# Output-projection section: normalised rows moved into the gate buffer, with new waits for reloading the residual tiles

A Trainium2 kernel in raw Bass, reviewed for correctness before it was run.

## The reference

~~~python
import math
import jax
import jax.numpy as jnp
from jax import lax
import numpy as np
D_MODEL = 1024
BATCH = 1
SEQ = 1024
DEPTH = 1
GRID_W = 64
CTX_LEN = 256
MIX_WIDTH = D_MODEL
ATTN_WIDTH = D_MODEL // 2
HEAD_DIM = 64
N_Q_HEADS = ATTN_WIDTH // HEAD_DIM
N_KV_HEADS = 2
GQA_GROUP = N_Q_HEADS // N_KV_HEADS
WINDOW = 128
BLOCK = 128
CONV_WIDTH_CH = MIX_WIDTH - ATTN_WIDTH
CONV_KERNEL = 31
FFN_HIDDEN = 2816
FFN_CONV = 3
ROPE_BASE = 10000.0
ROPE_AXIS_DIM = HEAD_DIM // 2
NORM_EPS = 1e-6
NEG_INF = -1e30
Q_COLS = N_Q_HEADS * HEAD_DIM
KV_COLS = N_KV_HEADS * HEAD_DIM
GLU_COLS = 2 * CONV_WIDTH_CH
IN_COLS = Q_COLS + 2 * KV_COLS + GLU_COLS
kernel_name = "hybrid_window_gqa_conformer_convffn_dit_layer"
def rms_norm(x, w):
    xf = x.astype(jnp.float32)
    y = xf * lax.rsqrt(jnp.mean(xf * xf, axis=-1, keepdims=True) + NORM_EPS)
    return (y * w.astype(jnp.float32)).astype(x.dtype)
def layer_norm(x, w, b):
    xf = x.astype(jnp.float32)
    mu = jnp.mean(xf, axis=-1, keepdims=True)
    var = jnp.mean(jnp.square(xf - mu), axis=-1, keepdims=True)
    y = (xf - mu) * lax.rsqrt(var + NORM_EPS)
    return (y * w.astype(jnp.float32) + b.astype(jnp.float32)).astype(x.dtype)
def modulate(h, shift, scale):
    return h * (1 + scale) + shift
def depthwise_conv(u, w, b):
    width = w.shape[0]
    pad = (width - 1) // 2
    y = lax.conv_general_dilated(
        u, w[:, None, :].astype(u.dtype), window_strides=(1,),
        padding=[(pad, pad)], dimension_numbers=("NWC", "WIO", "NWC"),
        feature_group_count=u.shape[-1])
    return y + b.astype(u.dtype)
def axial_rope_tables(row, col):
    inv = ROPE_BASE ** (-jnp.arange(0, ROPE_AXIS_DIM, 2, dtype=jnp.float32) / ROPE_AXIS_DIM)
    ang_r = row.astype(jnp.float32)[:, None] * inv
    ang_c = col.astype(jnp.float32)[:, None] * inv
    ang = jnp.concatenate([ang_r, ang_r, ang_c, ang_c], axis=-1)
    return jnp.cos(ang), jnp.sin(ang)
def rotate_half(u):
    u1, u2 = jnp.split(u, 2, axis=-1)
    return jnp.concatenate([-u2, u1], axis=-1)
def apply_axial_rope(x, cos, sin):
    s, hd = cos.shape
    shape = (s,) + (1,) * (x.ndim - 3) + (hd,)
    cos = cos.reshape(shape).astype(x.dtype)
    sin = sin.reshape(shape).astype(x.dtype)
    xr, xc = jnp.split(x, 2, axis=-1)
    rotated = jnp.concatenate([rotate_half(xr), rotate_half(xc)], axis=-1)
    return x * cos + rotated * sin
def windowed_gqa_with_context(q, k, v, k_ctx, v_ctx, sink):
    b, s = q.shape[0], q.shape[1]
    nb = s // BLOCK
    n_ctx = k_ctx.shape[1]
    scale = 1.0 / math.sqrt(HEAD_DIM)
    k_pad = jnp.pad(k, ((0, 0), (BLOCK, BLOCK), (0, 0), (0, 0)))
    v_pad = jnp.pad(v, ((0, 0), (BLOCK, BLOCK), (0, 0), (0, 0)))
    q_blocks = jnp.moveaxis(q.reshape(b, nb, BLOCK, N_KV_HEADS, GQA_GROUP, HEAD_DIM), 1, 0)
    offs_q = jnp.arange(BLOCK)
    offs_k = jnp.arange(3 * BLOCK)
    sink_col = jnp.broadcast_to(sink.astype(jnp.float32)[None, :, :, None, None],
                                (b, N_KV_HEADS, GQA_GROUP, BLOCK, 1))
    def one_block(args):
        i, qb = args
        kb = lax.dynamic_slice_in_dim(k_pad, i * BLOCK, 3 * BLOCK, axis=1)
        vb = lax.dynamic_slice_in_dim(v_pad, i * BLOCK, 3 * BLOCK, axis=1)
        qpos = i * BLOCK + offs_q
        kpos = (i - 1) * BLOCK + offs_k
        valid = ((jnp.abs(qpos[:, None] - kpos[None, :]) <= WINDOW)
                 & (kpos[None, :] >= 0) & (kpos[None, :] < s))
        s_loc = jnp.einsum("bqhgd,bkhd->bhgqk", qb, kb).astype(jnp.float32) * scale
        s_loc = jnp.where(valid, s_loc, NEG_INF)
        s_ctx = jnp.einsum("bqhgd,bkhd->bhgqk", qb, k_ctx).astype(jnp.float32) * scale
        p = jax.nn.softmax(jnp.concatenate([sink_col, s_ctx, s_loc], axis=-1), axis=-1)
        p = p.astype(v.dtype)
        o = (jnp.einsum("bhgqk,bkhd->bqhgd", p[..., 1:1 + n_ctx], v_ctx)
             + jnp.einsum("bhgqk,bkhd->bqhgd", p[..., 1 + n_ctx:], vb))
        return o
    out = lax.map(one_block, (jnp.arange(nb), q_blocks))
    return jnp.moveaxis(out, 0, 1).reshape(b, s, N_KV_HEADS * GQA_GROUP * HEAD_DIM)
def setup_inputs(seed: int = 0) -> dict:
    key = jax.random.key(seed)
    ks = jax.random.split(key, 24)
    f32 = jnp.float32
    def nrm(k, shape, scale):
        return jax.random.normal(k, shape, f32) * scale
    L = DEPTH
    return {
        "x": nrm(ks[0], (BATCH, SEQ, D_MODEL), 1.0),
        "c": nrm(ks[1], (BATCH, D_MODEL), 1.0),
        "ctx": nrm(ks[2], (BATCH, CTX_LEN, D_MODEL), 1.0),
        "c_ctx": nrm(ks[3], (D_MODEL,), 1.0),
        "w_mod": nrm(ks[4], (L, D_MODEL, 6 * D_MODEL), 0.5 * D_MODEL ** -0.5),
        "b_mod": nrm(ks[5], (L, 6 * D_MODEL), 0.02),
        "norm_mix_w": 1.0 + nrm(ks[6], (L, D_MODEL), 0.02),
        "w_in": nrm(ks[7], (L, D_MODEL, IN_COLS), D_MODEL ** -0.5),
        "q_norm_w": 1.0 + nrm(ks[8], (L, HEAD_DIM), 0.02),
        "k_norm_w": 1.0 + nrm(ks[9], (L, HEAD_DIM), 0.02),
        "sink_logit": nrm(ks[10], (L, N_Q_HEADS), 0.5),
        "conv_w": nrm(ks[11], (L, CONV_KERNEL, CONV_WIDTH_CH), CONV_KERNEL ** -0.5),
        "conv_b": nrm(ks[12], (L, CONV_WIDTH_CH), 0.02),
        "conv_norm_w": 1.0 + nrm(ks[13], (L, CONV_WIDTH_CH), 0.02),
        "conv_norm_b": nrm(ks[14], (L, CONV_WIDTH_CH), 0.02),
        "w_out": nrm(ks[15], (L, MIX_WIDTH, D_MODEL), MIX_WIDTH ** -0.5),
        "norm_ffn_w": 1.0 + nrm(ks[16], (L, D_MODEL), 0.02),
        "w_up": nrm(ks[17], (L, D_MODEL, 2 * FFN_HIDDEN), D_MODEL ** -0.5),
        "ffn_conv_w": nrm(ks[18], (L, FFN_CONV, 2 * FFN_HIDDEN), FFN_CONV ** -0.5),
        "ffn_conv_b": nrm(ks[19], (L, 2 * FFN_HIDDEN), 0.02),
        "w_down": nrm(ks[20], (L, FFN_HIDDEN, D_MODEL), FFN_HIDDEN ** -0.5),
    }
def reference(x, c, ctx, c_ctx, w_mod, b_mod, norm_mix_w, w_in, q_norm_w, k_norm_w,
              sink_logit, conv_w, conv_b, conv_norm_w, conv_norm_b, w_out,
              norm_ffn_w, w_up, ffn_conv_w, ffn_conv_b, w_down):
    b, s, d = x.shape
    rows = s // GRID_W
    row = jnp.broadcast_to(jnp.arange(rows)[:, None], (rows, GRID_W)).reshape(s)
    col = jnp.broadcast_to(jnp.arange(GRID_W)[None, :], (rows, GRID_W)).reshape(s)
    cos, sin = axial_rope_tables(row, col)
    for l in range(DEPTH):
        mod = jax.nn.silu(c) @ w_mod[l] + b_mod[l]
        sh1, sc1, g1, sh2, sc2, g2 = [m[:, None, :] for m in jnp.split(mod, 6, axis=-1)]
        mod_ctx = jax.nn.silu(c_ctx) @ w_mod[l] + b_mod[l]
        sh1c, sc1c = mod_ctx[:d], mod_ctx[d:2 * d]
        h = modulate(rms_norm(x, norm_mix_w[l]), sh1, sc1)
        hc = modulate(rms_norm(ctx, norm_mix_w[l]), sh1c, sc1c)
        proj = h @ w_in[l]
        q = proj[..., :Q_COLS].reshape(b, s, N_KV_HEADS, GQA_GROUP, HEAD_DIM)
        k = proj[..., Q_COLS:Q_COLS + KV_COLS].reshape(b, s, N_KV_HEADS, HEAD_DIM)
        v = proj[..., Q_COLS + KV_COLS:Q_COLS + 2 * KV_COLS].reshape(b, s, N_KV_HEADS, HEAD_DIM)
        glu_in = proj[..., Q_COLS + 2 * KV_COLS:]
        kv_ctx = hc @ w_in[l][:, Q_COLS:Q_COLS + 2 * KV_COLS]
        n_ctx = ctx.shape[1]
        k_ctx = rms_norm(kv_ctx[..., :KV_COLS].reshape(b, n_ctx, N_KV_HEADS, HEAD_DIM), k_norm_w[l])
        v_ctx = kv_ctx[..., KV_COLS:].reshape(b, n_ctx, N_KV_HEADS, HEAD_DIM)
        q = apply_axial_rope(rms_norm(q, q_norm_w[l]), cos, sin)
        k = apply_axial_rope(rms_norm(k, k_norm_w[l]), cos, sin)
        sink = sink_logit[l].reshape(N_KV_HEADS, GQA_GROUP)
        attn_out = windowed_gqa_with_context(q, k, v, k_ctx, v_ctx, sink)
        ga, gb = jnp.split(glu_in, 2, axis=-1)
        u = ga * jax.nn.sigmoid(gb)
        u = depthwise_conv(u, conv_w[l], conv_b[l])
        u = jax.nn.silu(layer_norm(u, conv_norm_w[l], conv_norm_b[l]))
        mix = jnp.concatenate([attn_out, u], axis=-1) @ w_out[l]
        x = x + g1 * mix
        h2 = modulate(rms_norm(x, norm_ffn_w[l]), sh2, sc2)
        up = depthwise_conv(h2 @ w_up[l], ffn_conv_w[l], ffn_conv_b[l])
        gate, val = jnp.split(up, 2, axis=-1)
        x = x + g2 * ((jax.nn.silu(gate) * val) @ w_down[l])
    return x
_drawn_inputs = setup_inputs
def setup_inputs(seed=0):
    import zlib
    import numpy as np
    out = dict(_drawn_inputs(seed))
    spreads = {}
    factors = {'ctx': 4.848,
     'b_mod': 2.882,
     'norm_mix_w': 8.0,
     'q_norm_w': 8.0,
     'k_norm_w': 8.0,
     'sink_logit': 8.0,
     'conv_b': 21.568,
     'conv_norm_w': 31.651,
     'conv_norm_b': 31.278,
     'norm_ffn_w': 8.0,
     'ffn_conv_b': 8.0}
    for name, (base, spread) in spreads.items():
        noise = np.random.default_rng([zlib.crc32(name.encode()), seed]).standard_normal(out[name].shape)
        drawn = base * np.exp(spread * noise) if base else spread * noise
        out[name] = jnp.asarray(drawn.astype(out[name].dtype))
    for name, factor in factors.items():
        out[name] = (out[name] * factor).astype(out[name].dtype)
    return out
~~~

## The kernel before

This version passed the check below.

Parts that the change does not touch are left out, as marked.

~~~python
import math
from contextlib import ExitStack
import concourse.bass as bass
from concourse import mybir
F32 = mybir.dt.float32
F32R = mybir.dt.float32r
ALU = mybir.AluOpType
ACT = mybir.ActivationFunctionType
AX = mybir.AxisListType
P = 128
D = 1024
T = 1024
CTX = 256
KT = D // P
TT = T // P
CT = CTX // P
HALF = 512
HD = 64
NH = 8
NG = 2
GQ = NH // NG
QC = NH * HD
KVC = 2 * NG * HD
QKV = QC + KVC
CC = 512
CTL = CC // P
TAPS = 31
PAD = TAPS // 2
FF = 2816
FT = FF // P
EPS = 1e-6
SCALE = 1.0 / math.sqrt(HD)
MASKED = -1e30
KEYS = CTX + T
C_C, C_CTX, C_NMIX, C_NFFN, C_BMOD = 0, 8, 16, 24, 32
C_CONVB, C_CNW, C_CNB = 80, 84, 88
N_A = 92
C_FB, C_FW0 = N_A, N_A + FT * 2
C_FW1, C_FW2 = N_A + FT * 4, N_A + FT * 6
C_CONVW = N_A + FT * 8
N_COLS = C_CONVW + CTL * TAPS
# ... lines 42 to 46 left out
def build(nc, x, c, ctx, c_ctx, w_mod, b_mod, norm_mix_w, w_in, q_norm_w, k_norm_w, sink_logit,
# ... lines 48 to 50 left out
    with es:
        mem = Memory(nc, 16512)
        at = mem.at
        ps = es.enter_context(nc.psum_tensor("ps", [P, 8, HALF], F32))
        x1_dram = nc.dram_tensor("x1_scratch", (T, D), F32, kind="Internal").ap()
        def sem(name):
            return es.enter_context(nc.semaphore(name))
# ... lines 58 to 61 left out
        dn_in = [sem("dn_in0"), sem("dn_in1")]
        ident = at(0, "ident", [P, P])
        identr = at(0.5, "identr", [P, P], F32R)
        ones = at(1, "ones", [P, P])
# ... lines 66 to 84 left out
        ss2 = scal[:, 108:116]
        rs2 = scal[:, 116:124]
        ffcur = [scal[:, 128:136], scal[:, 136:144]]
        msq = at(16.75, "msq", [P, TT + CT, NH + NG])
# ... lines 89 to 101 left out
        UW = T + 2 * PAD
# ... lines 103 to 113 left out
        POOL_CT = 1
        DVE_CT = [ct for ct in range(CTL) if ct != POOL_CT]
        NGL = 2 * CTL
        cs = at(109, "cs", [P, 2, TT, HD])
        sqj = at(113, "sqj", [P, 2, NH + NG, HD])
        with ExitStack() as s1:
            sem1 = lambda n: s1.enter_context(nc.semaphore(n))
# ... lines 121 to 141 left out
            BATCHES = [(0, 4), (4, TT), (TT, TT + CT)]
            NXB = 3
# ... lines 144 to 175 left out
            def _(pool):
                pool.memset(ident[:], 0.0).then_inc(const_step, 1)
                pool.memset(maskf[:], 0.0).then_inc(const_step, 1)
                pool.memset(ones[:], 1.0).then_inc(const_done, 1)
                pool.memset(meanw[:], 1.0 / CC).then_inc(const_done, 1)
                pool.wait_ge(const_step, 2)
                pool.affine_select(out=ident[:], in_=ident[:], compare_op=ALU.not_equal, fill=1.0, base=0,
                                   pattern=[[-1, P]], channel_multiplier=1).then_inc(const_done, 1)
                pool.affine_select(out=maskf[:, 0, :], in_=maskf[:, 0, :], compare_op=ALU.is_ge, fill=MASKED,
# ... lines 185 to 187 left out
                pool.wait_ge(const_done, 3)
                pool.tensor_copy(identr[:], ident[:]).then_inc(const_done, 1)
                pool.wait_ge(const_step, 4)
                pool.tensor_copy(mask_prev[:], maskf[:, 0, :]).then_inc(const_done, 1)
# ... lines 192 to 212 left out
            def _(pe):
                pe.wait_ge(const_done, 3)
                pe.wait_ge(c_in, 32)
                pe.transpose(ps[:, 7, 0:2 * KT], cvecs[0:2 * KT, :], ident[0:2 * KT, 0:2 * KT]).then_inc(vecT, 1)
                def vectors():
                    pe.wait_ge(silu_done, 2)
                    pe.wait_ge(vec_in, vec_total)
                    off = 2 * KT
                    for v, n in enumerate((N_A - 2 * KT, 4 * FT, 4 * FT, TAPS * CTL)):
                        last = pe.transpose(ps[:, 7, off:off + n], vecs[0:n, v, :], ident[0:n, 0:n])
                        off += n
                    last.then_inc(vecT, 1)
                def x_item(n):
# ... lines 226 to 230 left out
                    for t in range(4):
                        last = pe.transpose(ps[:, x_bank(n), t * P:(t + 1) * P], xs[:, 4 * hh + t, k * P:(k + 1) * P], ident[:])
                    last.then_inc(xT, 1)
                def ctx_item(n):
# ... lines 235 to 237 left out
                    for kk in range(2):
                        for t in range(CT):
                            k = 2 * (n - 2 * KT) + kk
                            last = pe.transpose(ps[:, x_bank(n), (2 * kk + t) * P:(2 * kk + t + 1) * P],
                                                cx[:, t, k * P:(k + 1) * P], ident[:])
                    last.then_inc(xT, 1)
                def mod_item(k):
# ... lines 245 to 263 left out
                for j in range(2 * KT):
                    last = pe.transpose(ps[:, 7, 2 * j:2 * j + 2], mrow[:, j * P:(j + 1) * P], ident[0:2, 0:2])
                last.then_inc(mod_T, 1)
                for n in range(NGL):
# ... lines 268 to 388 left out
            def _(dve):
                def norms(r):
# ... lines 391 to 396 left out
                    for t in range(t0, t1):
                        v = xs[:, t, :] if t < TT else cx[:, t - TT, :]
                        dve.tensor_scalar(v, v, rst[:, t:t + 1], None, ALU.mult).then_inc(xn_done, 1)
                def split_glu(n):
                    dve.wait_ge(gw_hi, n + 1)
# ... lines 402 to 452 left out
                dve.wait_ge(row_in, 48)
                dve.tensor_scalar(sinks[:, 1, :], sinks[:, 0, :], -1.0, None, ALU.mult).then_inc(ffs_done, 1)
                norms(2)
                split_glu(1)
# ... lines 457 to 479 left out
        NK = CT + TT
# ... lines 481 to 492 left out
        with ExitStack() as s3:
            sem3 = lambda n: s3.enter_context(nc.semaphore(n))
# ... lines 495 to 619 left out
        SW = CTX + 3 * P
        NGRP = 2 * TT
        NPT = 3
        NW = 4
# ... lines 624 to 637 left out
        SECTIONS = [(2, g1b), (3, shift2), (4, scale2), (5, g2b)]
        NMOD = len(SECTIONS) * KT
        with ExitStack() as s4:
            sem4 = lambda n: s4.enter_context(nc.semaphore(n))
# ... lines 642 to 693 left out
            def _(pe):
# ... lines 695 to 717 left out
                def turn(n, j):
# ... lines 719 to 723 left out
                    for hl in range(GQ):
                        last = pe.transpose(ps[:, 4 + it % 2, hl * P:(hl + 1) * P], pbuf[n % 2][:, hl, j * P:(j + 1) * P], ident[:])
                    last.then_inc(pt_T, 1)
                def values(n, j):
# ... lines 728 to 736 left out
                def turn_outputs(n):
                    pe.wait_ge(on_done, n + 1)
                    bank_read(n + 1)
                    for r in range(2):
                        last = pe.transpose(ps[:, 7, r * P:(r + 1) * P], on[:, r * P:(r + 1) * P], ident[:])
                    last.then_inc(oT, 1)
                def mean_of(buf, hh, signal):
# ... lines 744 to 800 left out
                    act.activation(pbuf[n % 2][:, hl, 0:w], score_ap(hh, w), ACT.Exp, scale=SCALE,
                                   bias=st[n % 2][:, 1, hl:hl + 1], accum_out=st[n % 2][:, 2, hl:hl + 1]).then_inc(exp_done, 1)
                def output_high(n):
                    i, g = divmod(n, NG)
                    act.wait_ge(oT, n + 1)
                    act.activation(hx[:, 2 * g:2 * g + 2, 0, i * P:(i + 1) * P],
                                   ps[:, 7, 0:2 * P].rearrange("p (r q) -> p r q", r=2), ACT.Copy).then_inc(o_hi, 1)
                def beside(n):
                    if n in (0, 1):
                        hh = n
                        for ct in range(CTL):
                            act.wait_ge(cent, CTL * hh + ct + 1)
                            act.activation(sqc[:, ct, half(hh)], cacc[:, ct, half(hh)], ACT.Square).then_inc(sq5, 1)
                    elif n == 4:
                        act.wait_ge(eps_done, 2)
                        act.activation(rstd[:], rstd[:], ACT.Sqrt).then_inc(sqrt5, 1)
                for hl in range(GQ):
                    exps(0, hl)
                for n in range(NGRP):
                    i, g, kts = head_steps(n)
                    act.wait_ge(arg_done, n + 1)
                    act.activation(st[n % 2][:, 3, :], st[n % 2][:, 3, :], ACT.Exp).then_inc(sexp_done, 1)
                    for j in range(len(kts)):
                        it = first_item[n] + j
                        act.wait_ge(pt_T, it + 1)
                        if it >= NPT:
                            act.wait_ge(pv_mm, it - NPT + 1)
                        act.activation(pt[:, it % NPT, :], ps[:, 4 + it % 2, :], ACT.Copy).then_inc(pt_out, 1)
                        if n + 1 < NGRP and j < GQ:
                            exps(n + 1, j)
                        if j == 3 and n:
                            output_high(n - 1)
                    beside(n)
                act.wait_ge(var_mm, 2)
                for ct in range(CTL):
                    act.wait_ge(scaled, CTL)
                    act.activation(cacc[:, ct, :], cacc[:, ct, :], ACT.Silu, scale=cols[:, C_CNW + ct:C_CNW + ct + 1],
                                   bias=cols[:, C_CNB + ct:C_CNB + ct + 1]).then_inc(silu5, 1)
                output_high(NGRP - 1)
                for ct in range(CTL):
                    act.wait_ge(silu5, ct + 1)
                    act.activation(hx[:, CTL + ct, 0, :], cacc[:, ct, :], ACT.Copy).then_inc(u_hi, 1)
                    r, hh = divmod(ct, 2)
                    act.wait_ge(row_mm, 4)
                    act.activation((g1b, g2b)[r][:, half(hh)], ps[:, 2 * r + hh, :], ACT.Copy).then_inc(row_out, 1)
            @block.vector
            def _(dve):
                def maxima(n, hl):
                    hh = GQ * n + hl
                    w = P * len(key_tiles(n // NG))
                    s = st[n % 2]
                    dve.wait_ge(qk_mm, hh + 1)
                    dve.reduce_max(s[:, 0, hl:hl + 1], score_ap(hh, w), axis=AX.X).then_inc(max_done, 1)
                    dve.wait_ge(max_done, hh + 1)
                    h = GQ * (n % NG) + hl
                    dve.tensor_scalar(s[:, 1, hl:hl + 1], s[:, 0, hl:hl + 1], -SCALE, sinks[:, 1, h:h + 1],
                                      ALU.mult, ALU.min).then_inc(negm_done, 1)
                def output_low(n):
                    i, g = divmod(n, NG)
                    dve.wait_ge(o_hi, n + 1)
                    dve.tensor_tensor(out=hx[:, 2 * g:2 * g + 2, 1, i * P:(i + 1) * P],
                                      in0=ps[:, 7, 0:2 * P].rearrange("p (r q) -> p r q", r=2),
                                      in1=f(hx[:, 2 * g:2 * g + 2, 0, i * P:(i + 1) * P]), op=ALU.subtract).then_inc(o_lo, 1)
                def beside(n):
                    if n in (0, 1):
                        hh = n
                        dve.wait_ge(mean_mm, n + 1)
                        for ct in range(CTL):
                            dve.tensor_tensor(out=cacc[:, ct, half(hh)], in0=cacc[:, ct, half(hh)], in1=ps[:, 7, :],
                                              op=ALU.subtract).then_inc(cent, 1)
                    elif n in (2, 3):
                        hh = n - 2
                        dve.wait_ge(var_mm, n - 1)
                        dve.tensor_scalar(rstd[:, half(hh)], ps[:, 7, :], EPS, None, ALU.add).then_inc(eps_done, 1)
                    elif n in (5, 6, 7, 8):
                        q = slice((n - 5) * CTX, (n - 4) * CTX)
                        if n == 5:
                            dve.wait_ge(sqrt5, 1)
                        dve.reciprocal(rstd[:, q], rstd[:, q]).then_inc(rec5, 1)
                for hl in range(GQ):
                    maxima(0, hl)
                for n in range(NGRP):
                    i, g, kts = head_steps(n)
                    s = st[n % 2]
                    dve.wait_ge(negm_done, GQ * (n + 1))
                    dve.tensor_tensor(out=s[:, 3, :], in0=sinks[:, 0, GQ * g:GQ * (g + 1)], in1=s[:, 1, :], op=ALU.add).then_inc(arg_done, 1)
                    for j in range(len(kts)):
                        if n + 1 < NGRP and j < GQ:
                            maxima(n + 1, j)
                        if j == 2:
                            beside(n)
                        if j == 3 and n:
                            output_low(n - 1)
                    dve.wait_ge(sexp_done, n + 1)
                    dve.wait_ge(exp_done, GQ * (n + 1))
                    dve.tensor_tensor(out=s[:, 2, :], in0=s[:, 2, :], in1=s[:, 3, :], op=ALU.add).then_inc(den_done, 1)
                    dve.wait_ge(den_done, n + 1)
                    dve.reciprocal(s[:, 2, :], s[:, 2, :]).then_inc(rec_done, 1)
                    dve.wait_ge(rec_done, n + 1)
                    dve.wait_ge(pv_mm, first_item[n + 1])
                    if n:
                        dve.wait_ge(oT, n)
                    dve.tensor_tensor(out=on[:].rearrange("p (h d) -> p h d", h=GQ),
                                      in0=ps[:, 6, 0:GQ * HD].rearrange("p (h d) -> p h d", h=GQ),
                                      in1=s[:, 2, :].unsqueeze(2).to_broadcast([P, GQ, HD]), op=ALU.mult).then_inc(on_done, 1)
                dve.wait_ge(col_mm, 1)
                dve.tensor_tensor(out=mod2, in0=ps[:, 4, 0:2 * KT], in1=cols[:, C_BMOD + 3 * KT:C_BMOD + 5 * KT], op=ALU.add).then_inc(col_add, 1)
                dve.wait_ge(col_add, 1)
                dve.scalar_tensor_tensor(out=A2, in0=mod2[:, KT:], scalar=1.0, in1=cols[:, C_NFFN:C_NFFN + KT],
                                         op0=ALU.add, op1=ALU.mult).then_inc(a2_done, 1)
                output_low(NGRP - 1)
                for ct in range(CTL):
                    dve.wait_ge(u_hi, ct + 1)
                    dve.tensor_tensor(out=hx[:, CTL + ct, 1, :], in0=cacc[:, ct, :], in1=f(hx[:, CTL + ct, 0, :]), op=ALU.subtract).then_inc(u_lo, 1)
        NXT = 4
        woh = at(51, "woh", [P, KT, D], F32R)
        wol = at(83, "wol", [P, KT, D], F32R)
        xt = at(34.75, "xt", [P, NXT, D])
        hm = at(18, "hm", [P, 2, KT, P])
        gm = at(26, "gm", [P, 2, D])
        uph = at(115, "uph", [P, 2, KT, P], F32R)
        upl = at(123, "upl", [P, 2, KT, P], F32R)
        up_raw = at(131, "up_raw", [P, 2, KT, P])
        wup = w_up[0].rearrange("(k p) n -> p k n", p=P)
        def up_half(pe, g, bank, hh):
            o, c_ = ps[:, bank, :], slice(hh * HALF, (hh + 1) * HALF)
            for k in range(KT):
                pe.matmul(o, uph[:, g, k, :], hx[:, k, 0, c_], start=(k == 0), stop=False)
                pe.matmul(o, uph[:, g, k, :], hx[:, k, 1, c_], start=False, stop=False)
                last = pe.matmul(o, upl[:, g, k, :], hx[:, k, 0, c_], start=False, stop=(k == KT - 1))
            return last
        def up_split_high(act, g):
            act.activation(uph[:, g], up_raw[:, g], ACT.Copy).then_inc(up_hi, 1)
        def up_split_low(dve, g):
            dve.tensor_tensor(out=upl[:, g], in0=up_raw[:, g], in1=f(uph[:, g]), op=ALU.subtract).then_inc(up_lo, 1)
        SPLIT_T = 5
        with ExitStack() as s5:
            sem5 = lambda n: s5.enter_context(nc.semaphore(n))
            wo_hi, wo_lo, xt_in = sem5("wo_hi"), sem5("wo_lo"), [sem5(f"xt_in{i}") for i in range(NXT)]
            wo_mm, gated, x1_done, x1_out = sem5("wo_mm"), sem5("gated"), sem5("x1_done"), sem5("x1_out")
            ssq, ms5, sq2, r5, xn5, xT5, mod5, h2_hi, h2_lo = (
                sem5(n) for n in ("ssq", "ms5", "sq2", "r5", "xn5", "xT5", "mod5", "h2_hi", "h2_lo"))
            block = s5.enter_context(nc.Block())
            @block.sync
            def _(sp):
                for k in range(4, KT):
                    sp.wait_ge(wo_lo, k - 3)
                    sp.dma_start(wo_raw[:, k % 4, :], w_out[0, k * P:(k + 1) * P, :]).then_inc(wo_in[k % 4], 16)
                for t in range(TT):
                    if t >= NXT:
                        sp.wait_ge(xT5, t - NXT + 1)
                    sp.dma_start(xt[:, t % NXT, :], x[0, t * P:(t + 1) * P, :]).then_inc(xt_in[t % NXT], 16)
                for g in range(2):
                    sp.dma_start(up_raw[:, g], wup[:, :, g * FF:g * FF + P]).then_inc(up_in[g], 16)
            @block.gpsimd
            def _(pool):
                for t in range(TT):
                    pool.wait_ge(x1_done, t + 1)
                    pool.dma_start(x1_dram[t * P:(t + 1) * P, :], xt[:, t % NXT, :]).then_inc(x1_out, 16)
                pool.wait_ge(x1_out, 16 * TT)
            @block.tensor
            def _(pe):
                def project(t, k):
                    b = 4 + 2 * (t % 2)
                    if k == 0 and t >= 2:
                        pe.wait_ge(gated, t - 1)
                    for v in range(2):
                        a = hx[:, k, v, t * P:(t + 1) * P]
                        for lo in range(2 - v):
                            for hh in range(2):
                                last = pe.matmul(ps[:, b + hh, :], a, (woh, wol)[lo][:, k, hh * HALF:(hh + 1) * HALF],
                                                 start=(k == 0 and v == 0 and lo == 0), stop=(k == KT - 1 and v == 1))
                    if k == KT - 1:
                        last.then_inc(wo_mm, 1)
                def turn(t):
                    b = 2 * (t % 2)
                    pe.wait_ge(xn5, t + 1)
                    if t >= 2:
                        pe.wait_ge(mod5, t - 1)
                    for k in range(KT):
                        last = pe.transpose(ps[:, b + k // 4, (k % 4) * P:(k % 4 + 1) * P], xt[:, t % NXT, k * P:(k + 1) * P], ident[:])
                    last.then_inc(xT5, 1)
                for k in range(KT):
                    pe.wait_ge(wo_lo, k + 1)
                    for t in range(2):
                        project(t, k)
                for t in range(2, TT):
                    for k in range(KT):
                        project(t, k)
                        if t == 2 and k == 3:
                            turn(0)
                        if k == 5:
                            turn(t - 1)
                pe.wait_ge(h2_lo, TT // 2)
                pe.wait_ge(up_lo, 1)
                up_half(pe, 0, 4, 0)
                turn(TT - 1)
                pe.wait_ge(up_lo, 2)
                pe.wait_ge(gated, TT)
                up_half(pe, 1, 6, 0)
            @block.scalar
            def _(act):
                for k in range(KT):
                    act.wait_ge(wo_in[k % 4], 16 * (k // 4 + 1))
                    act.activation(woh[:, k, :], wo_raw[:, k % 4, :], ACT.Copy).then_inc(wo_hi, 1)
                def square(t):
                    act.wait_ge(x1_done, t + 1)
                    if t >= 2:
                        act.wait_ge(h2_lo, t - 1)
                    act.activation(hm[:, t % 2].rearrange("p k n -> p (k n)"), xt[:, t % NXT, :], ACT.Square,
                                   accum_out=ss2[:, t:t + 1]).then_inc(ssq, 1)
                    act.wait_ge(ms5, t + 1)
                    act.activation(ss2[:, t:t + 1], ss2[:, t:t + 1], ACT.Sqrt).then_inc(sq2, 1)
                def modulate(t):
                    act.wait_ge(xT5, t + 1)
                    b = 2 * (t % 2)
                    for k in range(KT):
                        ins = act.activation(hm[:, t % 2, k, :], ps[:, b + k // 4, (k % 4) * P:(k % 4 + 1) * P], ACT.Identity,
                                             scale=A2[:, k:k + 1], bias=mod2[:, k:k + 1])
                    ins.then_inc(mod5, 1)
                    act.wait_ge(mod5, t + 1)
                    act.activation(hx[:, :, 0, t * P:(t + 1) * P], hm[:, t % 2], ACT.Copy).then_inc(h2_hi, 1)
                for t in range(2):
                    square(t)
                for t in range(2):
                    modulate(t)
                for t in range(2, TT):
                    square(t)
                    modulate(t)
                    if t == SPLIT_T:
                        for g in range(2):
                            act.wait_ge(up_in[g], 16)
                            up_split_high(act, g)
            @block.vector
            def _(dve):
                both = lambda b: ps[:, b:b + 2, :].rearrange("p b n -> p (b n)")
                for k in range(KT):
                    dve.wait_ge(wo_hi, k + 1)
                    dve.tensor_tensor(out=wol[:, k, :], in0=wo_raw[:, k % 4, :], in1=f(woh[:, k, :]), op=ALU.subtract).then_inc(wo_lo, 1)
                def residual(t):
                    b = 4 + 2 * (t % 2)
                    v = xt[:, t % NXT, :]
                    dve.wait_ge(wo_mm, t + 1)
                    dve.tensor_tensor(out=gm[:, t % 2], in0=both(b), in1=g1b[:], op=ALU.mult).then_inc(gated, 1)
                    dve.wait_ge(xt_in[t % NXT], 16 * (t // NXT + 1))
                    dve.wait_ge(gated, t + 1)
                    dve.tensor_tensor(out=v, in0=v, in1=gm[:, t % 2], op=ALU.add).then_inc(x1_done, 1)
                    dve.wait_ge(ssq, t + 1)
                    dve.tensor_scalar(ss2[:, t:t + 1], ss2[:, t:t + 1], 1.0 / D, EPS, ALU.mult, ALU.add).then_inc(ms5, 1)
                    dve.wait_ge(sq2, t + 1)
                    dve.reciprocal(rs2[:, t:t + 1], ss2[:, t:t + 1]).then_inc(r5, 1)
                    dve.wait_ge(r5, t + 1)
                    dve.wait_ge(x1_out, 16 * (t + 1))
                    dve.tensor_scalar(v, v, rs2[:, t:t + 1], None, ALU.mult).then_inc(xn5, 1)
                def low(t):
                    dve.wait_ge(h2_hi, t + 1)
                    dve.tensor_tensor(out=hx[:, :, 1, t * P:(t + 1) * P], in0=hm[:, t % 2], in1=f(hx[:, :, 0, t * P:(t + 1) * P]),
                                      op=ALU.subtract).then_inc(h2_lo, 1)
                for t in range(2):
                    residual(t)
                for t in range(2):
                    low(t)
                for t in range(2, TT):
                    residual(t)
                    low(t)
                    if t == SPLIT_T:
                        for g in range(2):
                            dve.wait_ge(up_hi, g + 1)
                            up_split_low(dve, g)
        hid = at(18, "hid", [P, FT, T])
        y = at(106, "y", [P, 2, T])
        dn_raw = at(139, "dn_raw", [P, 2, HALF])
        with ExitStack() as s6:
            sem6 = lambda n: s6.enter_context(nc.semaphore(n))
            up_mm = sem6("up_mm")
            cur_done, mid_tap, left_tap, side_taps, act_done, hid_done = (
                sem6(n) for n in ("cur_done", "mid_tap", "left_tap", "side_taps", "act_done", "hid_done"))
            block = s6.enter_context(nc.Block())
            def pairs(eng, body):
                for j in range(2):
                    body(j, j % 2, True, False)
                with eng.Fori(2, FT - 2, 2) as i:
                    for s in range(2):
                        body(i + s, s, False, False)
                for j in range(FT - 2, FT):
                    body(j, j % 2, False, True)
            @block.sync
            def _(sp):
                for s in range(2):
                    sp.dma_start(dn_raw[:, s, :], w_down[0, s * P:(s + 1) * P, 0:HALF]).then_inc(dn_in[s], 16)
                with sp.Fori(1, FT) as j:
                    for g in range(2):
                        sp.wait_ge(up_lo, 2 * j + g - 1)
                        sp.dma_start(up_raw[:, g], wup[:, :, bass.ds(g * FF + j * P, P)]).then_inc(up_in[g], 16)
            @block.tensor
            def _(pe):
                def body(j, s, first, final):
                    for g in range(2):
                        b = 4 * (1 - s) + 2 * g
                        pe.wait_ge(up_lo, 2 * j + g + 1)
                        if not first:
                            pe.wait_ge(side_taps, 2 * (j - 2) + g + 1)
                        if first and s == 0:
                            up_half(pe, g, b + 1, 1).then_inc(up_mm, 1)
                            continue
                        for k in range(KT):
                            for hh in range(2):
                                o, c_ = ps[:, b + hh, :], slice(hh * HALF, (hh + 1) * HALF)
                                pe.matmul(o, uph[:, g, k, :], hx[:, k, 0, c_], start=(k == 0), stop=False)
                                pe.matmul(o, uph[:, g, k, :], hx[:, k, 1, c_], start=False, stop=False)
                            for hh in range(2):
                                o, c_ = ps[:, b + hh, :], slice(hh * HALF, (hh + 1) * HALF)
                                last = pe.matmul(o, upl[:, g, k, :], hx[:, k, 0, c_], start=False, stop=(k == KT - 1))
                        last.then_inc(up_mm, 1)
                pairs(pe, body)
            def bank_pair(s, g):
                b = 4 * (1 - s) + 2 * g
                return ps[:, b:b + 2, :].rearrange("p b n -> p (b n)")
            @block.scalar
            def _(act):
                def split(j, g):
                    act.wait_ge(up_in[g], 16 * (j + 1))
                    act.wait_ge(up_mm, 2 * (j - 1) + g + 1)
                    up_split_high(act, g)
                def body(j, s, first, final, last=False):
                    for g in range(2):
                        if not last:
                            split(j + 1, g)
                        act.wait_ge(up_mm, 2 * j + g + 1)
                        act.wait_ge(cur_done, j + 1)
                        if not (first and s == 0):
                            act.wait_ge(hid_done, j)
                        act.activation(y[:, g, :], bank_pair(s, g), ACT.Identity, scale=ffcur[s][:, 4 * g + 1:4 * g + 2],
                                       bias=ffcur[s][:, 4 * g + 3:4 * g + 4]).then_inc(mid_tap, 1)
                    act.wait_ge(side_taps, 2 * j + 1)
                    act.activation(y[:, 0, :], y[:, 0, :], ACT.Silu).then_inc(act_done, 1)
                for j in range(2):
                    body(j, j % 2, True, False)
                with act.Fori(2, FT - 2, 2) as i:
                    for s in range(2):
                        body(i + s, s, False, False)
                body(FT - 2, 0, False, True)
                body(FT - 1, 1, False, True, last=True)
            @block.vector
            def _(dve):
                def split(j, g):
                    dve.wait_ge(up_hi, 2 * j + g + 1)
                    up_split_low(dve, g)
                def body(j, s, first, final, last=False):
                    dve.tensor_scalar(ffcur[s].unsqueeze(1), ffs[:, bass.ds(j, 1), :], 1.0, None, ALU.mult).then_inc(cur_done, 1)
                    dve.wait_ge(cur_done, j + 1)
                    for g in range(2):
                        if not last:
                            split(j + 1, g)
                        p = bank_pair(s, g)
                        dve.wait_ge(mid_tap, 2 * j + g + 1)
                        dve.scalar_tensor_tensor(out=y[:, g, 1:T], in0=p[:, 0:T - 1], scalar=ffcur[s][:, 4 * g:4 * g + 1],
                                                 in1=y[:, g, 1:T], op0=ALU.mult, op1=ALU.add).then_inc(left_tap, 1)
                        dve.wait_ge(left_tap, 2 * j + g + 1)
                        dve.scalar_tensor_tensor(out=y[:, g, 0:T - 1], in0=p[:, 1:T], scalar=ffcur[s][:, 4 * g + 2:4 * g + 3],
                                                 in1=y[:, g, 0:T - 1], op0=ALU.mult, op1=ALU.add).then_inc(side_taps, 1)
                    dve.wait_ge(act_done, j + 1)
                    dve.wait_ge(side_taps, 2 * j + 2)
                    dve.tensor_tensor(out=hid[:, bass.ds(j, 1), :], in0=y[:, 0:1, :], in1=y[:, 1:2, :], op=ALU.mult).then_inc(hid_done, 1)
                for j in range(2):
                    body(j, j % 2, True, False)
                with dve.Fori(2, FT - 2, 2) as i:
                    for s in range(2):
                        body(i + s, s, False, False)
                body(FT - 2, 0, False, True)
                body(FT - 1, 1, False, True, last=True)
        dnh = at(110, "dnh", [P, 2, HALF], F32R)
        dnl = at(114, "dnl", [P, 2, HALF], F32R)
        ah = at(118, "ah", [P, 2, T], F32R)
        al = at(126, "al", [P, 2, T], F32R)
        x1 = at(143, "x1", [P, TT, D])
        gout = at(175, "gout", [P, TT, HALF])
        with ExitStack() as s7:
            sem7 = lambda n: s7.enter_context(nc.semaphore(n))
            x1_in = sem7("x1_in")
            dn_hi, dn_lo, a_hi, a_lo, dn_mm, bank_mm, bank_out, res_done, stored = (
                sem7(n) for n in ("dn_hi", "dn_lo", "a_hi", "a_lo", "dn_mm", "bank_mm", "bank_out", "res_done", "stored"))
            block = s7.enter_context(nc.Block())
            def steps(eng, body):
                for half in range(2):
                    n0 = half * FT
                    for k in range(2):
                        body(n0 + k, k, half, k % 2, "first" if k == 0 else "peeled")
                    with eng.Fori(2, FT - 2, 2) as i:
                        for s in range(2):
                            body(i + (n0 + s), i + s, half, s, "loop")
                    for k in range(FT - 2, FT):
                        body(n0 + k, k, half, k % 2, "last" if k == FT - 1 else "loop")
            def early(kind, half):
                return half == 0 and kind in ("first", "peeled")
            @block.sync
            def _(sp):
                sp.dma_start(x1[:], x1_dram.rearrange("(t p) d -> p t d", p=P)).then_inc(x1_in, 16)
                def body(n, k, half, s, kind):
                    if early(kind, half):
                        return
                    sp.wait_ge(dn_lo, n - 1)
                    sp.dma_start(dn_raw[:, s, :], w_down[0, bass.ds(k * P, P), half * HALF:(half + 1) * HALF]).then_inc(dn_in[s], 16)
                steps(sp, body)
# ... lines 1205 to 1239 left out
            def _(dve):
# ... lines 1241 to 1247 left out
                def body(n, k, half, s, kind):
                    wait_step_done(dve, n, half, kind, k)
                    dve.tensor_scalar(ah[:, s:s + 1, :], hid[:, bass.ds(k, 1), :], 1.0, None, ALU.mult).then_inc(a_hi, 1)
                    dve.wait_ge(dn_hi, n + 1)
                    dve.tensor_tensor(out=dnl[:, s, :], in0=dn_raw[:, s, :], in1=f(dnh[:, s, :]), op=ALU.subtract).then_inc(dn_lo, 1)
# ... lines 1253 to 1280 left out
def rope_table(np):
    axis = HD // 2
    inv = (np.float32(10000.0) ** (-np.arange(0, axis, 2, dtype=np.float32) / np.float32(axis))).astype(np.float32)
    pos = np.arange(T)
    ang_r = (pos // 64).astype(np.float32)[:, None] * inv
    ang_c = (pos % 64).astype(np.float32)[:, None] * inv
    sign = np.repeat(np.array([-1.0, 1.0, -1.0, 1.0], np.float32), axis // 2)
    ang = np.concatenate([ang_r, ang_r, ang_c, ang_c], axis=-1)
    return np.stack([np.cos(ang), np.sin(ang) * sign]).astype(np.float32)
INPUTS = ["x", "c", "ctx", "c_ctx", "w_mod", "b_mod", "norm_mix_w", "w_in", "q_norm_w", "k_norm_w", "sink_logit",
          "conv_w", "conv_b", "conv_norm_w", "conv_norm_b", "w_out", "norm_ffn_w", "w_up", "ffn_conv_w",
          "ffn_conv_b", "w_down"]
def kernel(**inputs):
# ... lines 1294 to 1298 left out
    for name in INPUTS + ["rope"]:
        a = np.ascontiguousarray(rope_table(np) if name == "rope" else inputs[name])
        arrays[f"in_{name}"] = a
        args.append(nc.dram_tensor(f"in_{name}", a.shape, mybir.dt.from_np(a.dtype), kind="ExternalInput").ap())
    args.append(nc.dram_tensor("out_latent", (1, T, D), F32, kind="ExternalOutput").ap())
# ... lines 1304 to 1307 left out
~~~

## The change

The change takes the store of x1 to DRAM out of the vector engine's critical path. The normalised row is no longer written over `xt`. It goes into `gm[:, t % 2]`, whose gated product has already been consumed by the residual add, and the tensor engine transposes from there. The vector engine therefore need not wait for the store before it scales. The reload of an `xt` slot waits instead until both the scaling read and the x1 store of its previous tile are done.

~~~diff
--- before.py
+++ after.py
@@ -947,9 +947,10 @@
                     sp.wait_ge(wo_lo, k - 3)
                     sp.dma_start(wo_raw[:, k % 4, :], w_out[0, k * P:(k + 1) * P, :]).then_inc(wo_in[k % 4], 16)
                 for t in range(TT):
                     if t >= NXT:
-                        sp.wait_ge(xT5, t - NXT + 1)
+                        sp.wait_ge(xn5, t - NXT + 1)
+                        sp.wait_ge(x1_out, 16 * (t - NXT + 1))
                     sp.dma_start(xt[:, t % NXT, :], x[0, t * P:(t + 1) * P, :]).then_inc(xt_in[t % NXT], 16)
                 for g in range(2):
                     sp.dma_start(up_raw[:, g], wup[:, :, g * FF:g * FF + P]).then_inc(up_in[g], 16)
             @block.gpsimd
@@ -977,9 +978,9 @@
                     pe.wait_ge(xn5, t + 1)
                     if t >= 2:
                         pe.wait_ge(mod5, t - 1)
                     for k in range(KT):
-                        last = pe.transpose(ps[:, b + k // 4, (k % 4) * P:(k % 4 + 1) * P], xt[:, t % NXT, k * P:(k + 1) * P], ident[:])
+                        last = pe.transpose(ps[:, b + k // 4, (k % 4) * P:(k % 4 + 1) * P], gm[:, t % 2, k * P:(k + 1) * P], ident[:])
                     last.then_inc(xT5, 1)
                 for k in range(KT):
                     pe.wait_ge(wo_lo, k + 1)
                     for t in range(2):
@@ -1040,8 +1041,10 @@
                 def residual(t):
                     b = 4 + 2 * (t % 2)
                     v = xt[:, t % NXT, :]
                     dve.wait_ge(wo_mm, t + 1)
+                    if t >= 2:
+                        dve.wait_ge(xT5, t - 1)
                     dve.tensor_tensor(out=gm[:, t % 2], in0=both(b), in1=g1b[:], op=ALU.mult).then_inc(gated, 1)
                     dve.wait_ge(xt_in[t % NXT], 16 * (t // NXT + 1))
                     dve.wait_ge(gated, t + 1)
                     dve.tensor_tensor(out=v, in0=v, in1=gm[:, t % 2], op=ALU.add).then_inc(x1_done, 1)
@@ -1049,10 +1052,10 @@
                     dve.tensor_scalar(ss2[:, t:t + 1], ss2[:, t:t + 1], 1.0 / D, EPS, ALU.mult, ALU.add).then_inc(ms5, 1)
                     dve.wait_ge(sq2, t + 1)
                     dve.reciprocal(rs2[:, t:t + 1], ss2[:, t:t + 1]).then_inc(r5, 1)
                     dve.wait_ge(r5, t + 1)
-                    dve.wait_ge(x1_out, 16 * (t + 1))
-                    dve.tensor_scalar(v, v, rs2[:, t:t + 1], None, ALU.mult).then_inc(xn5, 1)
+                    dve.wait_ge(x1_done, t + 1)
+                    dve.tensor_scalar(gm[:, t % 2], v, rs2[:, t:t + 1], None, ALU.mult).then_inc(xn5, 1)
                 def low(t):
                     dve.wait_ge(h2_hi, t + 1)
                     dve.tensor_tensor(out=hx[:, :, 1, t * P:(t + 1) * P], in0=hm[:, t % 2], in1=f(hx[:, :, 0, t * P:(t + 1) * P]),
                                       op=ALU.subtract).then_inc(h2_lo, 1)
~~~

## The check

The check is the build for the chip, then a run in the instruction-level simulator with its race detector on. The run must end, and the outputs must be finite and agree with the reference within bounds. The ways it can end:

A. it passes
B. a data race: two accesses to the same memory (SBUF, PSUM or DRAM) that nothing orders, a PSUM bank conflict among them
C. a semaphore race: a wait that different increments can meet, or an increment or clear that is not ordered with a wait and can change what the wait sees
D. deadlock or hang: instructions wait on each other for ever, whether the build finds the cycle, the simulator stops, or the run times out
E. NaN or inf turns up in an output or on the way
F. wrong values: finite, but they differ from the reference by more than the check allows
G. a read of memory that was never written or still holds another tile's data, or an access out of bounds
H. the build refuses the kernel: no space, an operand or instruction that the hardware rules do not allow, or a check of the builder such as low-precision accumulation
I. the chip stops the program with an error

## The review, before the run

**gm, two slots.** The accesses for tile t are:
- the gated write;
- the read in `v = v + gm`;
- the new scaled write;
- the PE transposes.

The scaled write follows `dve.wait_ge(x1_done, t + 1)`, so the add has finished reading. `turn(t)` waits `xn5 >= t + 1`. The next gated write into the slot is residual(t+2), which waits `xT5 >= t + 1`, so turns 0..t are done. Safe, including write-after-write.

**xt, four slots.** The PE no longer reads it. ACT's square of tile t is covered because DVE waits `ssq` before it reaches `xn5`. DVE's add and scaling read are covered by `sp.wait_ge(xn5, t - NXT + 1)`. The remaining reader is the x1 store on the Pool queue, covered only by `sp.wait_ge(x1_out, 16 * (t - NXT + 1))`.

**x1_out.** This is the place that deserves the least trust. Pool loops over `pool.wait_ge(x1_done, t + 1)` and a `dma_start(...).then_inc(x1_out, 16)`, with one semaphore for all eight stores and no wait between them.

Before the change, residual(t) held `dve.wait_ge(x1_out, 16 * (t + 1))` ahead of its scaling. Residual(t+1) follows it on DVE, so `x1_done` could not reach t+2 until store t had landed. At most one store was in flight, and every threshold had one meaning.

That wait is now gone from DVE. Residual(1) raises `x1_done` to 2 after waiting on `wo_mm`, `xt_in[1]` and `gated`; its predecessor residual(0) waits on `ssq`, `sq2` and `r5`. None of these depends on store 0. Pool may therefore issue store 1 while store 0 is in flight.

SP at t = 4 waits `x1_out >= 16`. With stores 0 and 1 outstanding, that count can mix increments of both. The same holds at t = 5, 6 and 7 for 32, 48 and 64. Only the slot reload orders store t+4 after SP's wait for store t, so up to four stores may share the semaphore.

The Trainium skill's page "DMA: Bandwidth & Descriptors" states that a DMA's 16 increments come from engines that finish independently. It adds that two DMAs in flight on one semaphore can satisfy a threshold before the earlier has landed, and that sharing a queue does not order completions. SP could then overwrite `xt[:, 0]` while store 0 still reads it.

Typical timing may let store 0 land first, since residual(0)'s remaining chain and residual(1)'s two wide vector passes intervene. That is not an ordering. The load side avoids exactly this with one semaphore per slot, `xt_in[t % NXT]`, `wo_in[k % 4]` and `up_in[g]`. The final `pool.wait_ge(x1_out, 16 * TT)` needs every increment and is unambiguous.

**Deadlock.** Residual(t) needs `xT5 >= t - 1`. Turn(t-2) precedes the last matmul of project(t), which `wo_mm >= t + 1` already needs. Turns 0 and 1 need only residuals 0 and 1. SP's reload for tile 4 needs residual(0) and store 0. No cycle.

**PSUM.** Turn banks 0-3 still wait on `mod5`. Banks 4-7 wait on `gated`. `up_half(pe, 0, 4, 0)` follows turn(6), whose `xn5 >= 7` implies residual(6) has read banks 4 and 5. Safe.

**Layout and numerics.** `gm` spans 26-34 KiB, clear of `xt` at 34.75, and a gm slot has the same [P, D] shape as an xt slot. The stored x1 stays unnormalised because nothing scales `v` in place any more. The arithmetic is unchanged.

**Section end.** The x1 reload in the last section is still behind the full `x1_out` total.

Chances: A 0.14, B 0.07, C 0.74, D 0.02, E 0.005, F 0.01, G 0.005, H 0.005, I 0.005.

Forecast: C

## The result

The version failed with a semaphore race.

~~~text
SemaphoreRace: Pool (I-5088) increments semaphore 228:x1_out from 16 to 32 and is not ordered after SP (I-5071)'s wait for it >= 16, which can be met by Pool (I-5086) (incremented it to 16) and also by this update: on hardware the wait may pass after either.
~~~

## The repair

A later version passed the same check. Against the failing version:

~~~diff
--- before.py
+++ after.py
@@ -940,31 +940,29 @@
             wo_mm, gated, x1_done, x1_out = sem5("wo_mm"), sem5("gated"), sem5("x1_done"), sem5("x1_out")
             ssq, ms5, sq2, r5, xn5, xT5, mod5, h2_hi, h2_lo = (
                 sem5(n) for n in ("ssq", "ms5", "sq2", "r5", "xn5", "xT5", "mod5", "h2_hi", "h2_lo"))
             block = s5.enter_context(nc.Block())
             @block.sync
             def _(sp):
                 for k in range(4, KT):
                     sp.wait_ge(wo_lo, k - 3)
                     sp.dma_start(wo_raw[:, k % 4, :], w_out[0, k * P:(k + 1) * P, :]).then_inc(wo_in[k % 4], 16)
-                for t in range(TT):
-                    if t >= NXT:
-                        sp.wait_ge(xn5, t - NXT + 1)
-                        sp.wait_ge(x1_out, 16 * (t - NXT + 1))
-                    sp.dma_start(xt[:, t % NXT, :], x[0, t * P:(t + 1) * P, :]).then_inc(xt_in[t % NXT], 16)
+                for t in range(NXT):
+                    sp.dma_start(xt[:, t, :], x[0, t * P:(t + 1) * P, :]).then_inc(xt_in[t], 16)
                 for g in range(2):
                     sp.dma_start(up_raw[:, g], wup[:, :, g * FF:g * FF + P]).then_inc(up_in[g], 16)
-            @block.gpsimd
-            def _(pool):
                 for t in range(TT):
-                    pool.wait_ge(x1_done, t + 1)
-                    pool.dma_start(x1_dram[t * P:(t + 1) * P, :], xt[:, t % NXT, :]).then_inc(x1_out, 16)
-                pool.wait_ge(x1_out, 16 * TT)
+                    sp.wait_ge(x1_done, t + 1)
+                    sp.dma_start(x1_dram[t * P:(t + 1) * P, :], xt[:, t % NXT, :]).then_inc(x1_out, 16)
+                    sp.wait_ge(x1_out, 16 * (t + 1))
+                    if t + NXT < TT:
+                        sp.wait_ge(xn5, t + 1)
+                        sp.dma_start(xt[:, t % NXT, :], x[0, (t + NXT) * P:(t + NXT + 1) * P, :]).then_inc(xt_in[t % NXT], 16)
             @block.tensor
             def _(pe):
                 def project(t, k):
                     b = 4 + 2 * (t % 2)
                     if k == 0 and t >= 2:
                         pe.wait_ge(gated, t - 1)
                     for v in range(2):
                         a = hx[:, k, v, t * P:(t + 1) * P]
                         for lo in range(2 - v):
~~~

## Why

**The fault.** All eight x1 stores count on one semaphore. The failing version lets several stores be in flight while SP waits for a partial total of it.

The pool loop is unchanged. On each trip it runs `pool.wait_ge(x1_done, t + 1)` and then a `dma_start` with `.then_inc(x1_out, 16)`. It never waits for a store before issuing the next.

Before the change, DVE supplied that spacing. In residual(t), `dve.wait_ge(x1_out, 16 * (t + 1))` stood ahead of the scaling. The add that raises `x1_done` to t + 2 lies in residual(t+1), later in the same DVE program. Store t+1 was therefore ordered after a wait for the full count of store t.

The change removes that wait from DVE, so `x1_done` can reach 2 without store 0 having landed. It also adds `sp.wait_ge(x1_out, 16 * (t - NXT + 1))` on SP, which Pool never hears from before issuing store 1.

**The message, counted out.** With `NXT = 4`, SP's first such wait is at t = 4, with threshold 16 * (4 - 4 + 1) = 16. Pool I-5086 brings `x1_out` to 16, which is the first store, t = 0. Pool I-5088 takes it from 16 to 32, which is the second, t = 1.

Store 1 waits only for `x1_done >= 2`. Nothing orders its increment after SP's wait, so that wait can be met by either update. SP goes on to reload `xt[:, 0, :]`, whose old contents store 0 must still read. The later thresholds 32, 48 and 64 have the same weakness by the code; the message names only the first.

**The repair.** The stores move from Pool to SP, and each trip becomes one sequence:
- `sp.wait_ge(x1_done, t + 1)`;
- the store with `.then_inc(x1_out, 16)`;
- `sp.wait_ge(x1_out, 16 * (t + 1))`;
- for t + NXT < TT, `sp.wait_ge(xn5, t + 1)` and the reload of the slot.

The wait now stands between consecutive stores in the program of the engine that issues them. At most one store is in flight, 16 * (t + 1) can be reached only by stores 0 to t, and store t+1's increment is ordered after the wait. This is a cure, not a silencing: the reload really follows the landed store.

`sp.wait_ge(xn5, t + 1)` carries over the protection of DVE's scaling read. The last trip's wait for 128 replaces Pool's final `pool.wait_ge(x1_out, 16 * TT)`. The failing version's new use of `gm` and its `xT5` wait are untouched, so they were not at fault.

Moving the `up_raw` loads ahead of the store loop does not remove the race, but with the new SP order they cannot simply follow that loop. On DVE, `dve.wait_ge(up_hi, g + 1)` in trip t = 5 stands before residual(6). If the loads followed the store loop, SP would first need `x1_done >= 7`, which residual(6) raises, while DVE waited for `up_hi`, which needs those loads. That order would hang (not run).

**Not settled.** Two smaller repairs were not run. One is a semaphore per slot for the stores, like `xt_in[t % NXT]`. The other is `pool.wait_ge(x1_out, 16 * (t + 1))` after each store on Pool. The second would keep one store in flight, but store 1's increment would still not be ordered after SP's wait, so the checker might still object. The cost in time of the repair is not shown either.

## On a chip

It could do harm: the Trainium skill's page "DMA: Bandwidth & Descriptors" says a DMA's engines finish independently and that two DMAs in flight on one semaphore can meet a threshold before the earlier has landed. SP could then reload `xt[:, 0, :]` while store 0 still reads it, and wrong x1 rows would reach the last section. This rests on that page and the code; no chip run is shown, and timing may often hide it.

## The review in hindsight

The review forecast C and named the pair that the tool reported: SP's wait at t = 4 for 16, with stores 0 and 1 outstanding.

The deciding step was asking what the removed line had been doing besides protecting `xt`: "Before the change, residual(t) held `dve.wait_ge(x1_out, 16 * (t + 1))` ahead of its scaling." From there it followed that `x1_done` had paced the stores, and that "None of these depends on store 0" any longer.

It was also right to set aside the final wait for the total and to refuse likely timing as an ordering. Its clearing of the `gm` hand-over agrees with the repair, which leaves those lines alone. No real flaw in its reasoning shows.

## What to carry to other kernels

When a wait on a DMA's semaphore is removed or moved to another engine, check what else it ordered: it may have been the only thing keeping a second DMA on that semaphore from being issued. A wait for a partial total of a DMA semaphore can pass early if a later DMA's increments can arrive before the earlier DMA's are complete, so count how many DMAs can be in flight. Either place the wait between consecutive DMAs on the engine that issues them, as the repair does, or give each in-flight slot its own semaphore, as the skill page on DMA advises; in both cases check that the next DMA on that semaphore is ordered after the wait or after the earlier DMA is complete.
